# Explicit placement of the split activation window and the split weight pieces in SBUF, with new pools, alignment and gap tiles

A Trainium2 kernel in Tile, reviewed for correctness before it was run.

## The reference

~~~python
import math
import jax, jax.numpy as jnp
from jax import lax
import numpy as np
D_MODEL = 4096
BATCH = 1
SEQ = 256
DEPTH = 1
D_MIX = D_MODEL
D_ATTN = D_MIX // 2
HEAD_DIM = 128
N_HEADS = D_ATTN // HEAD_DIM
D_POOL = D_MIX - D_ATTN
POOL_SIZES = (2, 4, 8, 16)
N_POOL_GROUPS = len(POOL_SIZES)
POOL_GROUP_DIM = D_POOL // N_POOL_GROUPS
DILATED_PATTERNS = ((128, 1), (512, 4), (2048, 16))
Q_BLOCK = 128
EPS = 1e-6
kernel_name = "hybrid_dilated_attn_pool_adaln_block"
def rmsnorm(x, gain):
    xf = x.astype(jnp.float32)
    r = lax.rsqrt(jnp.mean(xf * xf, axis=-1, keepdims=True) + EPS)
    return (xf * r * gain.astype(jnp.float32)).astype(x.dtype)
def alibi_slopes(n_heads):
    return 2.0 ** (-8.0 * jnp.arange(1, n_heads + 1, dtype=jnp.float32) / n_heads)
def dilated_window_attention(q, k, v, window, dilation, slopes):
    B, S, H, E = q.shape
    span = window // dilation
    assert span <= Q_BLOCK
    L = S // dilation
    nb = -(-L // Q_BLOCK)
    Lp = nb * Q_BLOCK
    def to_residue(t):
        return t.reshape(B, L, dilation, H, E).transpose(0, 2, 3, 1, 4)
    z3 = ((0, 0), (0, 0), (0, 0))
    qr = jnp.pad(to_residue(q), z3 + ((0, Lp - L), (0, 0)))
    kr = jnp.pad(to_residue(k), z3 + ((Q_BLOCK, Lp - L), (0, 0)))
    vr = jnp.pad(to_residue(v), z3 + ((Q_BLOCK, Lp - L), (0, 0)))
    qb = qr.reshape(B, dilation, H, nb, Q_BLOCK, E)
    kb = kr.reshape(B, dilation, H, nb + 1, Q_BLOCK, E)
    vb = vr.reshape(B, dilation, H, nb + 1, Q_BLOCK, E)
    kb = jnp.concatenate([kb[:, :, :, :-1], kb[:, :, :, 1:]], axis=-2)
    vb = jnp.concatenate([vb[:, :, :, :-1], vb[:, :, :, 1:]], axis=-2)
    qi = jnp.arange(Q_BLOCK)[:, None]
    ki = jnp.arange(2 * Q_BLOCK)[None, :]
    rel = Q_BLOCK + qi - ki
    key_idx = jnp.arange(nb)[:, None, None] * Q_BLOCK + ki[None] - Q_BLOCK
    valid = (rel >= 0)[None] & (rel <= span)[None] & (key_idx >= 0)
    bias = -slopes[:, None, None] * (rel * dilation).astype(jnp.float32)[None]
    scale = 1.0 / math.sqrt(E)
    s = jnp.einsum('brhnqe,brhnke->brhnqk', qb, kb).astype(jnp.float32) * scale
    s = s + bias[:, None]
    s = jnp.where(valid, s, -jnp.inf)
    lse = jax.nn.logsumexp(s, axis=-1)
    p = jnp.exp(s - lse[..., None])
    o = jnp.einsum('brhnqk,brhnke->brhnqe', p.astype(v.dtype), vb)
    o = o.reshape(B, dilation, H, Lp, E)[:, :, :, :L]
    lse = lse.reshape(B, dilation, H, Lp)[:, :, :, :L]
    o = o.transpose(0, 3, 1, 2, 4).reshape(B, S, H, E)
    lse = lse.transpose(0, 3, 1, 2).reshape(B, S, H)
    return o, lse
def longnet_mixture(q, k, v):
    slopes = alibi_slopes(q.shape[2])
    outs, lses = [], []
    for window, dilation in DILATED_PATTERNS:
        o, lse = dilated_window_attention(q, k, v, window, dilation, slopes)
        outs.append(o)
        lses.append(lse)
    w = jax.nn.softmax(jnp.stack(lses, axis=0), axis=0)
    o = jnp.stack(outs, axis=0).astype(jnp.float32)
    return jnp.sum(w[..., None] * o, axis=0).astype(q.dtype)
def multiscale_pool(u, w_pool, pool_scale):
    B, S, _ = u.shape
    ug = u.reshape(B, S, N_POOL_GROUPS, POOL_GROUP_DIM)
    outs = []
    for g, w in enumerate(POOL_SIZES):
        xg = ug[:, :, g].astype(jnp.float32)
        cs = jnp.pad(jnp.cumsum(xg, axis=1), ((0, 0), (1, 0), (0, 0)))
        lagged = jnp.pad(cs, ((0, 0), (w - 1, 0), (0, 0)))[:, :S]
        count = jnp.minimum(jnp.arange(1, S + 1), w).astype(jnp.float32)[None, :, None]
        pooled = (cs[:, 1:] - lagged) / count - xg
        outs.append(jnp.einsum('bsc,cd->bsd', pooled.astype(u.dtype), w_pool[g]))
    return jnp.concatenate(outs, axis=-1) * pool_scale
def setup_inputs(seed: int = 0) -> dict:
    key = jax.random.key(seed)
    ks = jax.random.split(key, 12)
    f32 = jnp.float32
    x = jax.random.normal(ks[0], (BATCH, SEQ, D_MODEL), f32)
    c = jax.random.normal(ks[1], (BATCH, D_MODEL), f32)
    norm_gain = 1.0 + 0.05 * jax.random.normal(ks[2], (DEPTH, D_MODEL), f32)
    w_ada = jax.random.normal(ks[3], (DEPTH, D_MODEL, 3 * D_MODEL), f32) * D_MODEL ** -0.5
    b_ada = 0.02 * jax.random.normal(ks[4], (DEPTH, 3 * D_MODEL), f32)
    n_in = 4 * D_ATTN + 2 * D_POOL
    w_in = jax.random.normal(ks[5], (DEPTH, D_MODEL, n_in), f32) * D_MODEL ** -0.5
    w_pool = jax.random.normal(ks[6], (DEPTH, N_POOL_GROUPS, POOL_GROUP_DIM, POOL_GROUP_DIM), f32) * POOL_GROUP_DIM ** -0.5
    pool_scale = 0.5 + 0.1 * jax.random.normal(ks[7], (DEPTH, D_POOL), f32)
    w_out = jax.random.normal(ks[8], (DEPTH, D_MIX, D_MODEL), f32) * D_MIX ** -0.5
    final_gain = 1.0 + 0.05 * jax.random.normal(ks[9], (D_MODEL,), f32)
    return {"x": x, "c": c, "norm_gain": norm_gain, "w_ada": w_ada, "b_ada": b_ada,
            "w_in": w_in, "w_pool": w_pool, "pool_scale": pool_scale,
            "w_out": w_out, "final_gain": final_gain}
def reference(x, c, norm_gain, w_ada, b_ada, w_in, w_pool, pool_scale, w_out, final_gain):
    B, S, _ = x.shape
    c_act = jax.nn.silu(c)
    for l in range(DEPTH):
        mod = c_act @ w_ada[l] + b_ada[l]
        shift, scale, gate = jnp.split(mod, 3, axis=-1)
        h = rmsnorm(x, norm_gain[l])
        h = h * (1.0 + scale[:, None, :]) + shift[:, None, :]
        proj = jnp.einsum('bsd,dn->bsn', h, w_in[l])
        q, k, v, g_attn, u_pool, g_pool = jnp.split(
            proj, np.cumsum([D_ATTN, D_ATTN, D_ATTN, D_ATTN, D_POOL]).tolist(), axis=-1)
        q = q.reshape(B, S, N_HEADS, HEAD_DIM)
        k = k.reshape(B, S, N_HEADS, HEAD_DIM)
        v = v.reshape(B, S, N_HEADS, HEAD_DIM)
        y_attn = longnet_mixture(q, k, v).reshape(B, S, D_ATTN) * jax.nn.silu(g_attn)
        y_pool = multiscale_pool(u_pool, w_pool[l], pool_scale[l]) * jax.nn.silu(g_pool)
        y = jnp.concatenate([y_attn, y_pool], axis=-1) @ w_out[l]
        x = x + gate[:, None, :] * y
    return rmsnorm(x, final_gain)
_drawn_inputs = setup_inputs
def setup_inputs(seed=0):
    import zlib
    import numpy as np
    out = dict(_drawn_inputs(seed))
    spreads = {}
    factors = {'b_ada': 3.492}
    for name, (base, spread) in spreads.items():
        noise = np.random.default_rng([zlib.crc32(name.encode()), seed]).standard_normal(out[name].shape)
        drawn = base * np.exp(spread * noise) if base else spread * noise
        out[name] = __import__('jax').numpy.asarray(drawn.astype(out[name].dtype))
    for name, factor in factors.items():
        out[name] = (out[name] * factor).astype(out[name].dtype)
    return out
~~~

## The kernel before

This version passed the check below.

~~~python
from contextlib import ExitStack
import concourse.bass as bass
import concourse.tile as tile
from concourse import mybir
from concourse._compat import with_exitstack
F32 = mybir.dt.float32
F32R = mybir.dt.float32r
AF = mybir.ActivationFunctionType
ALU = mybir.AluOpType
AX = mybir.AxisListType
P = 128
S = 256
NT = S // P
D = 4096
KT = D // P
CH = 512
N_HEADS = 16
HG = 4
NHG = N_HEADS // HG
E = 128
EPS = 1e-6
POOL_SIZES = (2, 4, 8, 16)
PATTERNS = ((128, 1), (512, 4), (2048, 16))
UNITS = (2,) * 16
NU = len(UNITS)
US = [sum(UNITS[:i]) for i in range(NU + 1)]
HB = 2
A0 = 1
WIN = 5
LAG = 2
RATES = (0.8, 0.8, 0.8, 0.5, 0.46, 0.5, 0.5, 0.5, 0.48, 0.5, 0.5, 0.54)
DEPTH = 3
HOLD = 1
EARLY = 4
XSTEP = 0.2
NFLIP = 6
GATE1 = 0.65
GATE2 = 0.79
PIECE = 2
HELD = 6
SPARE = 0
RAWB = 7
WHB = 3
WLB = 3
PSB = 2
PSMB = 4
RAW = PIECE * CH
ADA_COST = 0.728 * PIECE
@with_exitstack
def tile_hybrid_block(
    ctx: ExitStack,
    tc: tile.TileContext,
    x: bass.AP,
    c: bass.AP,
    norm_gain: bass.AP,
    w_ada: bass.AP,
    b_ada: bass.AP,
    w_in: bass.AP,
    w_pool: bass.AP,
    pool_scale: bass.AP,
    w_out: bass.AP,
    final_gain: bass.AP,
    k_ident: bass.AP,
    k_att: bass.AP,
    k_band: bass.AP,
    out: bass.AP,
):
    nc = tc.nc
    PSUM = bass.MemoryType.PSUM
    const = ctx.enter_context(tc.tile_pool(name="const", bufs=1))
    accp = ctx.enter_context(tc.tile_pool(name="accp", bufs=1))
    strm = ctx.enter_context(tc.tile_pool(name="strm", bufs=2))
    def slot_a(shape, dtype=F32):
        return accp.tile(shape, dtype, name="sa", bufs=16)
    def slot_b(shape, dtype=F32):
        return accp.tile(shape, dtype, name="sb", bufs=8)
    ps = ctx.enter_context(tc.tile_pool(name="ps", bufs=PSB, space=PSUM))
    ps_m = ctx.enter_context(tc.tile_pool(name="ps_m", bufs=PSMB, space=PSUM))
    def misc():
        return ps_m.tile([P, CH], F32, name="psm")
    def raw_tile():
        return strm.tile([P, RAW], F32, name="raw", bufs=RAWB)
    x_v = x.rearrange("b (t p) d -> p (b t) d", p=P)
    out_v = out.rearrange("b (t p) d -> p (b t) d", p=P)
    wa_v = w_ada[0].rearrange("(k p) (three d) -> p k three d", p=P, three=3)
    wi_v = w_in[0].rearrange("(k p) n -> p k n", p=P)
    wo_v = w_out[0].rearrange("(k p) n -> p k n", p=P)
    ident = const.tile([P, P], F32, name="ident")
    rows = const.tile([P, P], F32, name="rows")
    rows_b = const.tile([P, P], F32, name="rows_b")
    colA = const.tile([P, P], F32, name="colA")
    colB = const.tile([P, 2 * KT], F32, name="colB")
    ones_m = const.tile([P, P], F32, name="ones_m")
    cact = const.tile([P, KT], F32, name="cact")
    ones = const.tile([P, 1], F32, name="ones")
    gb = const.tile([P, KT], F32, name="gb")
    ssq = const.tile([P, NT, 8], F32, name="ssq")
    rr = const.tile([P, NT], F32, name="rr")
    diag_r = const.tile([P, NT, P], F32, name="diag_r")
    NR = 3 * KT + 16
    nc.sync.dma_start(out=rows[0:KT], in_=c.rearrange("b (k p) -> (b k) p", p=P))
    nc.sync.dma_start(out=ident, in_=k_ident)
    nc.vector.memset(ones, 1.0)
    nc.vector.memset(ones_m, 1.0)
    pt = misc()
    nc.tensor.transpose(out=pt[:, 0:KT], in_=rows[0:KT], identity=ident[0:KT, 0:KT])
    nc.scalar.activation(out=cact, in_=pt[:, 0:KT], func=AF.Silu)
    gainc = colA[:, KT:2 * KT]
    psc = colA[:, 3 * KT:NR]
    def load_columns():
        nc.sync.dma_start(out=rows[KT:2 * KT], in_=norm_gain.rearrange("b (k p) -> (b k) p", p=P))
        nc.sync.dma_start(out=rows[3 * KT:NR], in_=pool_scale.rearrange("b (k p) -> (b k) p", p=P))
        nc.sync.dma_start(out=rows_b[0:2 * KT], in_=b_ada.rearrange("b (k p) -> (b k) p", p=P)[0:2 * KT])
        nc.vector.memset(rows[2 * KT:3 * KT], 0.0)
        pt = misc()
        nc.tensor.transpose(out=pt[:, 0:NR], in_=rows[0:NR], identity=ident[0:NR, 0:NR])
        nc.scalar.copy(out=colA[:, 0:NR], in_=pt[:, 0:NR])
        pt = misc()
        nc.tensor.transpose(out=pt[:, 0:2 * KT], in_=rows_b[0:2 * KT], identity=ident[0:2 * KT, 0:2 * KT])
        nc.vector.tensor_copy(colB, pt[:, 0:2 * KT])
        nc.vector.scalar_tensor_tensor(out=gb, in0=colB[:, KT:2 * KT], scalar=1.0, in1=gainc,
                                       op0=ALU.add, op1=ALU.mult)
    def rms_scale(ss, dst):
        nc.vector.tensor_reduce(out=dst, in_=ss, axis=AX.X, op=ALU.add)
        nc.vector.tensor_scalar(out=dst, in0=dst, scalar1=1.0 / D, scalar2=EPS,
                                op0=ALU.mult, op1=ALU.add)
        nc.scalar.activation(out=dst, in_=dst, func=AF.Sqrt)
        nc.vector.reciprocal(out=dst, in_=dst)
    def ada_acc(acc, rt, kts, width, init=None):
        for i, kt in enumerate(kts):
            r = rt[:, i * width:(i + 1) * width]
            if kt == 0 and init is None:
                nc.vector.tensor_scalar(out=acc, in0=r, scalar1=cact[:, 0:1], scalar2=None, op0=ALU.mult)
            else:
                nc.vector.scalar_tensor_tensor(out=acc, in0=r, scalar=cact[:, kt:kt + 1],
                                               in1=init if kt == 0 else acc,
                                               op0=ALU.mult, op1=ALU.add)
    delayed = []
    def late_work(f, lag=None):
        delayed.append(f)
        while len(delayed) > (HOLD if lag is None else lag):
            delayed.pop(0)()
    def flush_work():
        while delayed:
            delayed.pop(0)()
    def ada_tasks(u, pool):
        w = 2 * UNITS[u] * P
        n = RAW // w
        cs = slice(US[u] * P, US[u + 1] * P)
        acc = []
        tasks = []
        for a in range(0, KT, n):
            kts = list(range(a, min(KT, a + n)))
            def f(kts=kts):
                if not acc:
                    acc.append(pool.tile([P, 2 * HB * P], F32, name="aacc")[:, 0:w])
                rt = raw_tile()
                m = len(kts)
                v = rt[:, 0:m * w].rearrange("p (n s d) -> p n s d", n=m, s=2)
                if m == 1:
                    nc.sync.dma_start(out=v[:, 0], in_=wa_v[:, kts[0], 0:2, cs])
                else:
                    for i in range(2):
                        nc.sync.dma_start(out=v[:, :, i], in_=wa_v[:, kts[0]:kts[-1] + 1, i, cs])
                late_work(lambda: ada_acc(acc[0], rt, kts, w))
            tasks.append(f)
        return acc, tasks
    hs = {}
    htile = {}
    def build_h(u, acc, pool, xT):
        flush_work()
        uk, k0 = UNITS[u], US[u]
        pc = misc()
        for j in range(2 * uk):
            nc.tensor.matmul(pc[:, j:j + 1], lhsT=acc[:, j * P:(j + 1) * P], rhs=ones, start=True, stop=True)
        s12 = strm.tile([P, 2, HB], F32, name="s12")
        ks = slice(k0, k0 + uk)
        nc.vector.tensor_tensor(out=s12[:, 0, 0:uk], in0=pc[:, 0:uk], in1=colB[:, ks], op=ALU.add)
        nc.vector.tensor_tensor(out=s12[:, 1, 0:uk], in0=pc[:, uk:2 * uk], in1=gainc[:, ks], op=ALU.mult)
        nc.vector.tensor_tensor(out=s12[:, 1, 0:uk], in0=s12[:, 1, 0:uk], in1=gb[:, ks], op=ALU.add)
        for a in range(0, uk, 2):
            kk = k0 + a
            if kk % HB == 0:
                htile[kk // HB] = [pool.tile([P, HB, S], F32R, name=n) for n in ("hh", "hl")]
            hh, hl = [v[:, kk % HB:kk % HB + 2] for v in htile[kk // HB]]
            hf = strm.tile([P, 2, S], F32, name="hf")
            for i in range(2):
                nc.scalar.activation(out=hf[:, i], in_=xT[:, kk + i], func=AF.Identity,
                                     scale=s12[:, 1, a + i:a + i + 1], bias=s12[:, 0, a + i:a + i + 1])
            nc.scalar.copy(out=hh, in_=hf)
            nc.vector.tensor_tensor(out=hl, in0=hf, in1=hh.bitcast(F32), op=ALU.subtract)
            for i in range(2):
                hs[kk + i] = (hh[:, i], hl[:, i])
    def split_piece(src, n, spare=False):
        rt = raw_tile()
        v = rt.rearrange("p (k n) -> p k n", n=CH)
        nc.sync.dma_start(out=v[:, 0:n], in_=src)
        if spare:
            wh, wl = [slot_a([P, PIECE, CH], F32R) for _ in range(2)]
        else:
            wh = strm.tile([P, PIECE, CH], F32R, name="wh", bufs=WHB)
            wl = strm.tile([P, PIECE, CH], F32R, name="wl", bufs=WLB)
        nc.scalar.copy(out=wh[:, 0:n], in_=v[:, 0:n])
        nc.vector.tensor_tensor(out=wl[:, 0:n], in0=v[:, 0:n], in1=wh[:, 0:n].bitcast(F32), op=ALU.subtract)
        return wh, wl
    def products(pt, hv, wh, wl, first, last):
        n = len(hv)
        seq = [(t, i, p, wh) for i in range(n) for t in range(NT) for p in range(2)]
        seq += [(t, i, 0, wl) for t in range(NT) for i in range(n)]
        for e, (t, i, p, w) in enumerate(seq):
            started = first and not any(q[0] == t for q in seq[:e])
            ended = last and not any(q[0] == t for q in seq[e + 1:])
            nc.tensor.matmul(pt[t], lhsT=hv[i][p][:, t * P:(t + 1) * P], rhs=w[:, i], start=started, stop=ended)
    chains = []
    pending = []
    hooks = []
    def tick(n):
        for f in hooks:
            f(n)
        for ch in list(chains):
            ch.pop(0)()
            if not ch:
                chains.remove(ch)
        if pending and len(chains) < DEPTH and not (chains and pending[0][0] == "alone"):
            ch = pending.pop(0)
            if ch[0] == "alone":
                ch.pop(0)
            ch.pop(0)()
            if ch:
                chains.append(ch)
    order = []
    for i in range(NHG):
        order += [i, 4 + i, 8 + i, 12 + i]
    for g in range(len(POOL_SIZES)):
        order += [16 + g, 20 + g]
    accs = {}
    def visit(ch, ka, kb):
        pt = ps.tile([P, NT, CH], F32, name="mm")
        npc = -(-(kb - ka) // PIECE)
        szs = [(kb - ka) // npc + (1 if i < (kb - ka) % npc else 0) for i in range(npc)]
        k = ka
        for n in szs:
            wh, wl = split_piece(wi_v[:, k:k + n, ch * CH:(ch + 1) * CH], n)
            hv = [hs[k + i] for i in range(n)]
            products([pt[:, t] for t in range(NT)], hv, wh, wl, k == ka, k + n == kb)
            k += n
            tick(n)
        if ka == 0:
            accs[ch] = (slot_b if 8 <= ch < 16 else slot_a)([P, NT, CH])
            nc.scalar.copy(out=accs[ch], in_=pt)
        else:
            nc.vector.tensor_tensor(out=accs[ch], in0=pt, in1=accs[ch], op=ALU.add)
    def merge(a, b):
        done = 0
        for i, f in enumerate(a):
            f()
            want = min(len(b), len(b) * (i + 1) // len(a))
            while done < want:
                b[done]()
                done += 1
    h_cm = ExitStack()
    ada_cm = ExitStack()
    hp = h_cm.enter_context(tc.tile_pool(name="hp", bufs=WIN, side="right"))
    adap = ada_cm.enter_context(tc.tile_pool(name="ada", bufs=2, side="right"))
    NCH = len(order)
    done = [0] * NCH
    used = [0] * NCH
    with tc.tile_pool(name="xp", bufs=1) as xp:
        xT = xp.tile([P, KT, S], F32, name="xT")
        first = [ada_tasks(u, adap) for u in range(A0)]
        todo = [f for _, t in first for f in t]
        xs = []
        todo.insert(EARLY, load_columns)
        def load_x(q):
            xs.append(slot_b([P, NT, CH]))
            nc.sync.dma_start(out=xs[q], in_=x_v[:, :, q * CH:(q + 1) * CH])
            for t in range(NT):
                junk = strm.tile([P, 2, S], F32, name="hf").rearrange("p a s -> p (a s)")
                nc.scalar.activation(out=junk, in_=xs[q][:, t], func=AF.Square, accum_out=ssq[:, t, q:q + 1])
        def r_ready():
            rms_scale(ssq, rr)
            for t in range(NT):
                nc.vector.tensor_scalar(out=diag_r[:, t], in0=ident, scalar1=rr[:, t:t + 1], scalar2=None,
                                        op0=ALU.mult)
        def flip_x(q):
            for a in range(2):
                px = misc()
                for i in range(2):
                    for t in range(NT):
                        nc.tensor.matmul(px[:, i * S + t * P:i * S + (t + 1) * P],
                                         lhsT=xs[q][:, t, (2 * a + i) * P:(2 * a + i + 1) * P], rhs=diag_r[:, t],
                                         start=True, stop=True)
                dst = xT[:, q * 4 + 2 * a:q * 4 + 2 * a + 2].rearrange("p k t -> p (k t)")
                nc.scalar.copy(out=dst, in_=px)
        nx = 0
        for i, f in enumerate(todo):
            f()
            while i >= EARLY and nx < 8 and (nx + 1) * XSTEP <= (i - EARLY + 1):
                load_x(nx)
                nx += 1
                if nx == 8:
                    r_ready()
                    for q in range(NFLIP):
                        flip_x(q)
        for u in range(A0):
            build_h(u, first[u][0][0], hp, xT)
        for q in range(NFLIP, 8):
            flip_x(q)
        state = {"ready": A0, "built": A0, "cur": ada_tasks(A0, adap), "credit": 0.0, "age": 0}
        def ada_hook(n):
            st = state
            st["credit"] += n * RATES[min(st["built"], len(RATES) - 1)]
            st["age"] += 1
            while st["cur"] and st["cur"][1] and st["credit"] > 0:
                if len(st["cur"][1]) == 1 and min(used) < ((US[st["built"] + 1] - 1) // HB - WIN + 1) * HB:
                    st["credit"] = 0.0
                    break
                st["cur"][1].pop(0)()
                st["credit"] -= ADA_COST
            if st["cur"] and not st["cur"][1]:
                u = st["built"]
                build_h(u, st["cur"][0][0], hp, xT)
                st["built"] += 1
                st["age"] = 0
                st["cur"] = ada_tasks(u + 1, adap) if u + 1 < NU else None
            if st["age"] >= LAG:
                st["ready"] = st["built"]
        hooks.append(ada_hook)
        ptr = 0
        while state["ready"] < NU:
            c = ptr % NCH
            ptr += 1
            ka, kb = done[c], US[state["ready"]]
            if ka < kb:
                done[c] = kb
                visit(order[c], ka, kb)
                used[c] = kb
            else:
                ada_hook(1.0)
        hooks.remove(ada_hook)
    ada_cm.close()
    late = ctx.enter_context(tc.tile_pool(name="late", bufs=1, reuse_waits="tile"))
    attc = late.tile([P, 2, 3 * P], F32, name="attc")
    band = late.tile([P, 4, 2 * P + 16], F32, name="band")
    nc.sync.dma_start(out=attc, in_=k_att)
    nc.sync.dma_start(out=band, in_=k_band)
    yh = [None] * 8
    yl = [None] * 8
    qT = {}
    ydone = [0] * 8
    def transposed(ch, scale):
        stages = []
        for hf in range(HG // 2):
            def f(hf=hf):
                if hf == 0:
                    qT[ch] = late.tile([P, HG, S], F32, name="tq", bufs=3)
                pt = misc()
                for j in range(2):
                    hd = hf * 2 + j
                    for t in range(NT):
                        nc.tensor.transpose(out=pt[:, j * S + t * P:j * S + (t + 1) * P],
                                            in_=accs[ch][:, t, hd * E:(hd + 1) * E], identity=ident)
                nc.scalar.mul(out=qT[ch][:, 2 * hf:2 * hf + 2], in_=pt, mul=scale)
            stages.append(f)
        return stages
    def gating(i):
        sg = accs[12 + i]
        nc.scalar.activation(out=sg, in_=sg, func=AF.Silu)
        yh[i] = slot_a([P, HG, S], F32R)
        yl[i] = slot_a([P, HG, S], F32R)
    def head(i, j):
        v = accs[8 + i]
        sg = accs[12 + i]
        hd = i * HG + j
        hsl = slice(j * E, (j + 1) * E)
        slope = 2.0 ** (-8.0 * (hd + 1) / N_HEADS)
        k = {}
        def scores():
            qt, kt = qT[i], qT[4 + i]
            pt = misc()
            nc.tensor.matmul(pt[:, 0:P], lhsT=qt[:, j, 0:P], rhs=kt[:, j, 0:P], start=True, stop=True)
            nc.tensor.matmul(pt[:, P:3 * P], lhsT=qt[:, j, P:S], rhs=kt[:, j], start=True, stop=True)
            tt = late.tile([P, 3 * P], F32, name="sm", bufs=5)
            nc.vector.scalar_tensor_tensor(out=tt, in0=attc[:, 0], scalar=slope, in1=pt[:, 0:3 * P],
                                           op0=ALU.mult, op1=ALU.subtract)
            st = k["st"] = late.tile([P, 3, 2], F32, name="st", bufs=5)
            pr = k["pr"] = late.tile([P, 3 * P], F32, name="sm", bufs=5)
            for t, sl in ((0, slice(0, P)), (1, slice(P, 3 * P))):
                nc.vector.tensor_reduce(out=st[:, 0, t:t + 1], in_=tt[:, sl], axis=AX.X, op=ALU.min)
                nc.scalar.activation(out=pr[:, sl], in_=tt[:, sl], func=AF.Exp, scale=-1.0, bias=st[:, 0, t:t + 1])
            for t, sl in ((0, slice(0, P)), (1, slice(P, 3 * P))):
                nc.vector.scalar_tensor_tensor(out=pr[:, sl], in0=pr[:, sl], scalar=1.0, in1=attc[:, 1, sl],
                                               op0=ALU.mult, op1=ALU.mult, accum_out=st[:, 1, t:t + 1])
            nc.vector.reciprocal(out=st[:, 2], in_=st[:, 1])
        def flip():
            pt = misc()
            for b in range(3):
                nc.tensor.transpose(out=pt[:, b * P:(b + 1) * P], in_=k["pr"][:, b * P:(b + 1) * P], identity=ident)
            k["prT"] = late.tile([P, 3 * P], F32, name="sm", bufs=5)
            nc.scalar.copy(out=k["prT"], in_=pt[:, 0:3 * P])
        def mix():
            po = misc()
            prT = k["prT"]
            nc.tensor.matmul(po[:, 0:P], lhsT=prT[:, 0:P], rhs=v[:, 0, hsl], start=True, stop=True)
            nc.tensor.matmul(po[:, P:2 * P], lhsT=prT[:, P:2 * P], rhs=v[:, 0, hsl], start=True, stop=False)
            nc.tensor.matmul(po[:, P:2 * P], lhsT=prT[:, 2 * P:3 * P], rhs=v[:, 1, hsl], start=False, stop=True)
            y = k["y"] = late.tile([P, S], F32, name="y", bufs=2).rearrange("p (t e) -> p t e", e=E)
            for t in range(NT):
                nc.vector.scalar_tensor_tensor(out=y[:, t], in0=po[:, t * P:(t + 1) * P],
                                               scalar=k["st"][:, 2, t:t + 1], in1=sg[:, t, hsl],
                                               op0=ALU.mult, op1=ALU.mult)
        def store():
            pt = misc()
            for t in range(NT):
                nc.tensor.transpose(out=pt[:, t * P:(t + 1) * P], in_=k["y"][:, t], identity=ident)
            nc.scalar.copy(out=yh[i][:, j], in_=pt[:, 0:S])
            nc.vector.tensor_tensor(out=yl[i][:, j], in0=pt[:, 0:S], in1=yh[i][:, j].bitcast(F32), op=ALU.subtract)
            ydone[i] += 1
        return [scores, flip, mix, store]
    def pool_mix(g):
        u, gp = accs[16 + g], accs[20 + g]
        k = {}
        stages = []
        def gate_t(a):
            if a == 0:
                k["sg"] = late.tile([P, 4, S], F32, name="tq", bufs=3)
            pt = misc()
            for j in range(2):
                cs = slice((2 * a + j) * P, (2 * a + j + 1) * P)
                for t in range(NT):
                    nc.tensor.transpose(out=pt[:, j * S + t * P:j * S + (t + 1) * P], in_=gp[:, t, cs], identity=ident)
            nc.scalar.activation(out=k["sg"][:, 2 * a:2 * a + 2], in_=pt, func=AF.Silu)
        def band_t(a):
            if a == 0:
                k["ph"] = late.tile([P, 4, S], F32R, name="tq", bufs=3)
                k["pl"] = late.tile([P, 4, S], F32R, name="tq", bufs=3)
            pt = misc()
            for j in range(2):
                cs = slice((2 * a + j) * P, (2 * a + j + 1) * P)
                o = j * S
                nc.tensor.matmul(pt[:, o:o + P], lhsT=u[:, 0, cs], rhs=band[:, g, 0:P], start=True, stop=True)
                nc.tensor.matmul(pt[:, o + P:o + S], lhsT=u[:, 1, cs], rhs=band[:, g, P:S], start=True, stop=False)
                nc.tensor.matmul(pt[:, o + P:o + P + 16], lhsT=u[:, 0, cs], rhs=band[:, g, S:S + 16],
                                 start=False, stop=True)
            c2 = slice(2 * a, 2 * a + 2)
            nc.scalar.copy(out=k["ph"][:, c2], in_=pt)
            nc.vector.tensor_tensor(out=k["pl"][:, c2], in0=pt.rearrange("p (c s) -> p c s", s=S),
                                    in1=k["ph"][:, c2].bitcast(F32), op=ALU.subtract)
        def lin():
            yh[4 + g] = slot_a([P, HG, S], F32R)
            yl[4 + g] = slot_a([P, HG, S], F32R)
            po = [misc(), misc()]
            wv = w_pool[0, g].rearrange("(k p) n -> p k n", p=P)
            w = [split_piece(wv[:, 2 * a:2 * a + 2], 2) for a in range(2)]
            for d in range(4):
                o = po[d // 2][:, (d % 2) * S:(d % 2 + 1) * S]
                ds = slice(d * P, (d + 1) * P)
                for c_ in range(4):
                    wh, wl = w[c_ // 2][0][:, c_ % 2, ds], w[c_ // 2][1][:, c_ % 2, ds]
                    ph, pl = k["ph"][:, c_], k["pl"][:, c_]
                    nc.tensor.matmul(o, lhsT=wh, rhs=ph, start=(c_ == 0), stop=False)
                    nc.tensor.matmul(o, lhsT=wh, rhs=pl, start=False, stop=False)
                    nc.tensor.matmul(o, lhsT=wl, rhs=ph, start=False, stop=(c_ == 3))
            for d in range(4):
                y = late.tile([P, S], F32, name="y", bufs=2)
                nc.vector.scalar_tensor_tensor(out=y, in0=po[d // 2][:, (d % 2) * S:(d % 2 + 1) * S],
                                               scalar=psc[:, g * 4 + d:g * 4 + d + 1],
                                               in1=k["sg"][:, d], op0=ALU.mult, op1=ALU.mult)
                nc.scalar.copy(out=yh[4 + g][:, d], in_=y)
                nc.vector.tensor_tensor(out=yl[4 + g][:, d], in0=y, in1=yh[4 + g][:, d].bitcast(F32), op=ALU.subtract)
                ydone[4 + g] += 1
        def both(f, g_, a):
            f(a)
            g_(a)
        return ["alone", lambda: both(band_t, gate_t, 0), lambda: both(band_t, gate_t, 1), lin]
    gates = {}
    bz = late.tile([P, CH], F32, name="bz")
    nc.gpsimd.memset(bz, 0.0)
    bg_v = b_ada[:, 2 * D:3 * D]
    def gate_tasks(sl, gpool):
        acc = []
        tasks = []
        for a in range(0, KT, PIECE):
            kts = list(range(a, min(KT, a + PIECE)))
            def f(kts=kts):
                if not acc:
                    acc.append(gpool.tile([P, CH], F32, name="gacc", bufs=1))
                    nc.sync.dma_start(out=bz[0:1], in_=bg_v[:, sl * CH:(sl + 1) * CH])
                rt = raw_tile()
                n = len(kts)
                v = rt[:, 0:n * CH].rearrange("p (k n) -> p k n", n=CH)
                nc.sync.dma_start(out=v, in_=wa_v[:, kts[0]:kts[0] + n, 2, sl * CH:(sl + 1) * CH])
                late_work(lambda: ada_acc(acc[0], rt, kts, CH, bz))
            tasks.append(f)
        def fin():
            flush_work()
            pg = misc()
            nc.tensor.matmul(pg, lhsT=ones_m, rhs=acc[0], start=True, stop=True)
            gates[sl] = late.tile([P, CH], F32, name="gt", bufs=6)
            nc.scalar.copy(out=gates[sl], in_=pg)
        tasks.append(fin)
        return tasks
    gate_q = []
    for sl in range(8):
        gate_q += gate_tasks(sl, strm)
    GPS = len(gate_q) // 8
    gst = {"rate": GATE1, "credit": 0.0}
    def gate_hook(n):
        gst["credit"] += gst["rate"] * n / PIECE
        while gate_q and gst["credit"] > 0:
            gate_q.pop(0)()
            gst["credit"] -= 1.0
    hooks.append(gate_hook)
    for c, ch in enumerate(order):
        visit(ch, done[c], KT)
        if ch < 4:
            pending.append(transposed(ch, 1.0 / E ** 0.5))
        elif ch < 8:
            pending.append(transposed(ch, 1.0))
        elif 12 <= ch < 16:
            i = ch - 12
            gating(i)
            pending.extend(head(i, j) for j in range(HG))
        elif ch >= 20:
            pending.append(pool_mix(ch - 20))
    h_cm.close()
    gst["rate"] = GATE2
    fin = ctx.enter_context(tc.tile_pool(name="fin", bufs=1, side="right", reuse_waits="tile"))
    xn = []
    ss2 = const.tile([P, NT, 8], F32, name="ss2")
    r2 = const.tile([P, NT], F32, name="r2")
    fg_v = final_gain.rearrange("(a n) -> a n", a=1)
    def need_gate(n):
        while len(gate_q) > GPS * (7 - n):
            gate_q.pop(0)()
    def prods_of_tile(pt, t, pieces, last):
        seq = []
        for hv, wh, wl in pieces:
            seq += [(hv[i][p], w[:, i]) for i in range(len(hv)) for p, w in ((0, wh), (1, wh), (0, wl))]
        for e, (h, w) in enumerate(seq):
            nc.tensor.matmul(pt[t], lhsT=h[:, t * P:(t + 1) * P], rhs=w, start=False,
                             stop=last and e == len(seq) - 1)
    def finish(t, fg):
        dst = r2[:, t:t + 1]
        rms_scale(ss2[:, t], dst)
        for n in range(8):
            v = xn[n][:, t]
            if n == 7:
                nc.vector.scalar_tensor_tensor(out=v, in0=v, scalar=dst, in1=fg, op0=ALU.mult, op1=ALU.mult)
            elif n % 2 == 0:
                nc.vector.tensor_scalar(out=v, in0=v, scalar1=dst, scalar2=None, op0=ALU.mult)
            else:
                nc.scalar.mul(out=v, in_=v, mul=dst)
            nc.sync.dma_start(out=out_v[:, t, n * CH:(n + 1) * CH], in_=v)
    def out_chunk(n):
        cs = slice(n * CH, (n + 1) * CH)
        if n < 7:
            pw = ps.tile([P, NT, CH], F32, name="mm")
            pt = [pw[:, t] for t in range(NT)]
        else:
            pt = [misc() for t in range(NT)]
        xn.append(slot_b([P, NT, CH]))
        nc.sync.dma_start(out=xn[n], in_=x_v[:, :, cs])
        fg = fin.tile([P, CH], F32, name="fg")
        nc.sync.dma_start(out=fg, in_=fg_v[:, cs].to_broadcast([P, CH]))
        k = 0
        held = []
        while k < KT:
            m = min(PIECE, KT - k)
            if k + 2 * PIECE >= KT > k + PIECE:
                need_gate(n)
            wh, wl = split_piece(wo_v[:, k:k + m, cs], m, n == 7 and KT - HELD * PIECE <= k < KT - SPARE * PIECE)
            while not all(ydone[kk // HG] == HG for kk in range(k, k + m)):
                tick(0)
            yv = [(yh[kk // 4][:, kk % 4], yl[kk // 4][:, kk % 4]) for kk in range(k, k + m)]
            if n == 7 and k + m > KT - HELD * PIECE:
                held.append((yv, wh, wl))
                prods_of_tile(pt, 0, held[-1:], k + m == KT)
            else:
                products(pt, yv, wh, wl, k == 0, k + m == KT)
            k += m
            tick(m)
        xc = xn[n]
        gt = gates[n]
        y = fin.tile([P, NT, CH], F32, name="yo")
        def close(tp):
            w = [P, tp.stop - tp.start, CH]
            src = pw if n < 7 else pt[tp.start].unsqueeze(1)
            nc.vector.tensor_tensor(out=y[:, tp], in0=src, in1=gt.unsqueeze(1).to_broadcast(w), op=ALU.mult)
            nc.vector.tensor_tensor(out=xc[:, tp], in0=y[:, tp], in1=xc[:, tp], op=ALU.add)
            for t in range(tp.start, tp.stop):
                nc.scalar.activation(out=y[:, t], in_=xc[:, t], func=AF.Square, accum_out=ss2[:, t, n:n + 1])
        if n < 7:
            close(slice(0, NT))
            nc.vector.tensor_tensor(out=xc, in0=xc, in1=fg.unsqueeze(1).to_broadcast([P, NT, CH]), op=ALU.mult)
        else:
            nc.scalar.activation(out=r2, in_=ss2[:, :, 6], func=AF.Sqrt)
            for t in range(NT):
                if t > 0:
                    prods_of_tile(pt, t, held, True)
                close(slice(t, t + 1))
                finish(t, fg)
    for n in range(8):
        out_chunk(n)
_INS = ['x', 'c', 'norm_gain', 'w_ada', 'b_ada', 'w_in', 'w_pool', 'pool_scale', 'w_out', 'final_gain']
_OUTS = [((1, 256, 4096), 'float32')]
def shape_constants():
    import numpy as np
    ident = np.eye(P, dtype=np.float32)
    t = np.arange(S)[:, None]
    s = np.arange(S)[None, :]
    cnt = np.zeros((S, S), np.float32)
    for window, dil in PATTERNS:
        cnt += ((t >= s) & (t - s <= window) & ((t - s) % dil == 0)).astype(np.float32)
    dist = np.where(cnt > 0, (t - s).astype(np.float32), np.float32(1e30))
    att = np.zeros((P, 2, 3 * P), np.float32)
    for i, m in enumerate((dist, cnt)):
        att[:, i, 0:P] = m[0:P, 0:P]
        att[:, i, P:] = m[P:, :]
    band = np.zeros((P, len(POOL_SIZES), 2 * P + 16), np.float32)
    for g, w in enumerate(POOL_SIZES):
        ti, to = np.arange(S)[:, None], np.arange(S)[None, :]
        m = ((ti <= to) & (ti > to - w)) / np.minimum(to + 1, w) - (ti == to)
        band[:, g, 0:P] = m[0:P, 0:P]
        band[:, g, P:S] = m[P:, P:]
        band[:, g, S:] = m[0:P, P:P + 16]
    return {"ident": ident, "att": att, "band": band}
def kernel(**inputs):
    import numpy as _np
    import concourse.bacc as _bacc
    import concourse.tile as _tile
    from concourse import mybir as _mybir
    from concourse.bass_utils import run_bass_kernel_spmd as _run
    nc = _bacc.Bacc("TRN2", target_bir_lowering=False, num_devices=1, dynamic_dma_scratch_size=1024)
    arrays, args = {}, []
    for name in _INS:
        a = _np.ascontiguousarray(inputs[name])
        arrays[f"in_{name}_dram"] = a
        args.append(nc.dram_tensor(f"in_{name}_dram", a.shape, _mybir.dt.from_np(a.dtype), kind="ExternalInput").ap())
    for name, a in shape_constants().items():
        arrays[f"in_const_{name}_dram"] = a
        args.append(nc.dram_tensor(f"in_const_{name}_dram", a.shape, _mybir.dt.from_np(a.dtype), kind="ExternalInput").ap())
    for i, (shape, dtype) in enumerate(_OUTS):
        dt = _mybir.dt.from_np(_np.dtype(dtype))
        args.append(nc.dram_tensor(f"out_{i}_dram", shape, dt, kind="ExternalOutput").ap())
    with _tile.TileContext(nc) as tc:
        tile_hybrid_block(tc, *args)
    r = _run(nc, [arrays], core_ids=[0])
    got = tuple(r.results[0][f"out_{i}_dram"] for i in range(len(_OUTS)))
    return got[0]
~~~

## The change

The change fixes where the float32r operands of the big projections sit in SBUF. The five-deep window of `hh`/`hl` tiles gets one name per window position, with the first two positions in a new `low` pool and the rest in `hp`. The three `wh`/`wl` pairs move from `strm` to a new pool `wp`, also with one name per position. Small gap tiles and a 512-byte alignment set the offsets, while the rotation order and the arithmetic stay as they were.

~~~diff
--- before.py
+++ after.py
@@ -43,8 +43,11 @@
 WHB = 3
 WLB = 3
 PSB = 2
 PSMB = 4
+LOW_H = 2
+GAP_H = (0, 32, 0, 64, 192)
+GAP_W = (0, 32, 224)
 RAW = PIECE * CH
 ADA_COST = 0.728 * PIECE
 @with_exitstack
 def tile_hybrid_block(
@@ -67,10 +70,19 @@
 ):
     nc = tc.nc
     PSUM = bass.MemoryType.PSUM
     const = ctx.enter_context(tc.tile_pool(name="const", bufs=1))
+    low = ctx.enter_context(tc.tile_pool(name="low", bufs=1))
     accp = ctx.enter_context(tc.tile_pool(name="accp", bufs=1))
+    wp = ctx.enter_context(tc.tile_pool(name="wp", bufs=1))
     strm = ctx.enter_context(tc.tile_pool(name="strm", bufs=2))
+    placed = set()
+    def placed_tile(pool, shape, name, gap):
+        if name not in placed:
+            placed.add(name)
+            if gap > 0:
+                pool.tile([P, gap // 4], F32, name=name + "_gap")
+        return pool.tile(shape, F32R, name=name, align_bytes=512 if gap == 0 else None)
     def slot_a(shape, dtype=F32):
         return accp.tile(shape, dtype, name="sa", bufs=16)
     def slot_b(shape, dtype=F32):
         return accp.tile(shape, dtype, name="sb", bufs=8)
@@ -180,9 +192,12 @@
         nc.vector.tensor_tensor(out=s12[:, 1, 0:uk], in0=s12[:, 1, 0:uk], in1=gb[:, ks], op=ALU.add)
         for a in range(0, uk, 2):
             kk = k0 + a
             if kk % HB == 0:
-                htile[kk // HB] = [pool.tile([P, HB, S], F32R, name=n) for n in ("hh", "hl")]
+                j = kk // HB % WIN
+                home = low if j < LOW_H else pool
+                htile[kk // HB] = [placed_tile(home, [P, HB, S], f"{n}{j}", GAP_H[j] if n == "hh" else -1)
+                                   for n in ("hh", "hl")]
             hh, hl = [v[:, kk % HB:kk % HB + 2] for v in htile[kk // HB]]
             hf = strm.tile([P, 2, S], F32, name="hf")
             for i in range(2):
                 nc.scalar.activation(out=hf[:, i], in_=xT[:, kk + i], func=AF.Identity,
@@ -190,17 +205,19 @@
             nc.scalar.copy(out=hh, in_=hf)
             nc.vector.tensor_tensor(out=hl, in0=hf, in1=hh.bitcast(F32), op=ALU.subtract)
             for i in range(2):
                 hs[kk + i] = (hh[:, i], hl[:, i])
+    turn = [0]
     def split_piece(src, n, spare=False):
         rt = raw_tile()
         v = rt.rearrange("p (k n) -> p k n", n=CH)
         nc.sync.dma_start(out=v[:, 0:n], in_=src)
         if spare:
             wh, wl = [slot_a([P, PIECE, CH], F32R) for _ in range(2)]
         else:
-            wh = strm.tile([P, PIECE, CH], F32R, name="wh", bufs=WHB)
-            wl = strm.tile([P, PIECE, CH], F32R, name="wl", bufs=WLB)
+            j = turn[0] % WHB
+            turn[0] += 1
+            wh, wl = [placed_tile(wp, [P, PIECE, CH], f"{n}{j}", GAP_W[j] if n == "wh" else -1) for n in ("wh", "wl")]
         nc.scalar.copy(out=wh[:, 0:n], in_=v[:, 0:n])
         nc.vector.tensor_tensor(out=wl[:, 0:n], in0=v[:, 0:n], in1=wh[:, 0:n].bitcast(F32), op=ALU.subtract)
         return wh, wl
     def products(pt, hv, wh, wl, first, last):
~~~

## The check

The check is the build for the chip, then a run in the instruction-level simulator with its race detector on. The run must end, and the outputs must be finite and agree with the reference within bounds. The ways it can end:

A. it passes
B. a data race: two accesses to the same memory (SBUF, PSUM or DRAM) that nothing orders, a PSUM bank conflict among them
C. a semaphore race: a wait that different increments can meet, or an increment or clear that is not ordered with a wait and can change what the wait sees
D. deadlock or hang: instructions wait on each other for ever, whether the build finds the cycle, the simulator stops, or the run times out
E. NaN or inf turns up in an output or on the way
F. wrong values: finite, but they differ from the reference by more than the check allows
G. a read of memory that was never written or still holds another tile's data, or an access out of bounds
H. the build refuses the kernel: no space, an operand or instruction that the hardware rules do not allow, or a check of the builder such as low-precision accumulation
I. the chip stops the program with an error

## The review, before the run

**SBUF space (highest risk).** A tag gets as many slots as its pool's `bufs`, unless the tile call overrides it. The old code relied on this: `pool.tile([P, HB, S], F32R, name=n)` in a pool with `bufs=WIN` gave `hh` and `hl` five slots each.

The new names for `j` from 2 to 4 are `hh2, hl2, hh3, hl3, hh4, hl4`. `home` is `low` only for `j < LOW_H`, so these six go to `hp`. The diff leaves the line `hp = h_cm.enter_context(tc.tile_pool(name="hp", bufs=WIN, side="right"))` unchanged, and `placed_tile` passes no `bufs`. Each position therefore asks for five slots instead of one.

Bytes per partition before the change:
- `const` is about 4320.
- `accp` is 24 × 4096 = 98304.
- `strm` is 28672 + 4096 + 64 + 24576 + 2048 = 59456.
- `hp` is 2 × 5 × 2048 = 20480, and `ada` is 4096.
- `xp` is 32768. `late` is about 43936 and opens after `xp` and `ada` close.
- The peak with `late` and `hp` live is about 226496.

The Trainium skill's page "SBUF — State Buffer" gives 224 KiB active per partition on trn2, which is 229376. `dynamic_dma_scratch_size=1024` also suggests some of that is reserved. The old kernel had only a few KiB to spare.

Bytes per partition after the change:
- `low` is 4 × 2048 + 32 = 8224.
- `wp` is 6 × 4096 + 256 = 24832.
- `strm` falls to 34880.
- `hp` is 6 × 5 × 2048 = 61440, plus up to 5 × 256 for its gap tiles.
- In the `xp` phase: 4320 + 8224 + 98304 + 24832 + 34880 + 32768 + 4096 + 62720 = 270144.
- In the `late` phase: about 277216.

Both exceed 229376 by more than 40 KB. A gentler allocator does not rescue it. Units 2, 7, 12 and their neighbours give each `hp` name three tiles. Capping slots at three still leaves 36864 for `hp`, so the phases need about 244544 and 251616.

With one slot per name, `hp` would be about 12.5 KB and the whole layout would fit, barely. That appears to be the intended budget. The allocation should fail before any instruction runs.

**Window reuse.** `j = kk // HB % WIN` with `HB = 2` and 16 units returns to a position every five units. The guard in `ada_hook` using `min(used)` still holds back the last load until the old position has been consumed. A single-slot `hh0` is thus reused no earlier than one of the five old slots. No new wait cycle appears.

**Weight pieces.** `turn[0] % WHB` gives three positions in rotation, and `WHB == WLB`. Each `wp` name has one slot, matching the old three-slot ring. The `spare` path takes `slot_a` tiles and leaves `turn` alone. Tile orders each overwrite behind the matmuls that read the old piece.

**Gap tiles and alignment.** A gap tile is created once, never written and never read, so no uninitialised read follows. Only a name with gap 0 asks for 512-byte alignment. `gap // 4` is an integer for every nonzero value. Whether `align_bytes` is accepted cannot be seen here; a refusal would also be a build failure.

**Pool lifetime.** `low` and `wp` live to the end. `hp` closes after the last `visit` that reads `hs`. `wp` is opened before the first `split_piece`.

**PSUM, semaphores, numerics.** No PSUM tile, bank, accumulation flag, DMA or operand dtype changes. `hh`, `hl`, `wh` and `wl` keep their shapes and F32R dtype, and the arithmetic is identical.

The least trusted place is the untouched `bufs=WIN` on `hp` under the new per-position names.

Chances: A 6%, B 1%, C 0.5%, D 2%, E 0.5%, F 0.5%, G 1%, H 88%, I 0.5%.

Forecast: H.

## The result

The version was refused by the build.

~~~text
ValueError: Not enough space for pool "hp" with 61.71875 kb per partition, max_allocated=0 in MemoryType.SB. There was 55.34375 kb per partition left
  Pool allocated at kernel.py:280
  line 664, in kernel: tile_hybrid_block(tc, *args)
~~~

## The repair

A later version passed the same check. Against the failing version:

~~~diff
--- before.py
+++ after.py
@@ -80,8 +80,8 @@
         if name not in placed:
             placed.add(name)
             if gap > 0:
-                pool.tile([P, gap // 4], F32, name=name + "_gap")
-        return pool.tile(shape, F32R, name=name, align_bytes=512 if gap == 0 else None)
+                pool.tile([P, gap // 4], F32, name=name + "_gap", bufs=1)
+        return pool.tile(shape, F32R, name=name, bufs=1, align_bytes=512 if gap == 0 else None)
     def slot_a(shape, dtype=F32):
         return accp.tile(shape, dtype, name="sa", bufs=16)
     def slot_b(shape, dtype=F32):
@@ -99,10 +99,10 @@
     wo_v = w_out[0].rearrange("(k p) n -> p k n", p=P)
     ident = const.tile([P, P], F32, name="ident")
     rows = const.tile([P, P], F32, name="rows")
-    rows_b = const.tile([P, P], F32, name="rows_b")
     colA = const.tile([P, P], F32, name="colA")
     colB = const.tile([P, 2 * KT], F32, name="colB")
     ones_m = const.tile([P, P], F32, name="ones_m")
+    rows_b = ones_m
     cact = const.tile([P, KT], F32, name="cact")
     ones = const.tile([P, 1], F32, name="ones")
     gb = const.tile([P, KT], F32, name="gb")
@@ -113,7 +113,6 @@
     nc.sync.dma_start(out=rows[0:KT], in_=c.rearrange("b (k p) -> (b k) p", p=P))
     nc.sync.dma_start(out=ident, in_=k_ident)
     nc.vector.memset(ones, 1.0)
-    nc.vector.memset(ones_m, 1.0)
     pt = misc()
     nc.tensor.transpose(out=pt[:, 0:KT], in_=rows[0:KT], identity=ident[0:KT, 0:KT])
     nc.scalar.activation(out=cact, in_=pt[:, 0:KT], func=AF.Silu)
@@ -130,6 +129,7 @@
         pt = misc()
         nc.tensor.transpose(out=pt[:, 0:2 * KT], in_=rows_b[0:2 * KT], identity=ident[0:2 * KT, 0:2 * KT])
         nc.vector.tensor_copy(colB, pt[:, 0:2 * KT])
+        nc.vector.memset(ones_m, 1.0)
         nc.vector.scalar_tensor_tensor(out=gb, in0=colB[:, KT:2 * KT], scalar=1.0, in1=gainc,
                                        op0=ALU.add, op1=ALU.mult)
     def rms_scale(ss, dst):
~~~

## Which parts matter

Each of these was run through the same check:

- the repair without its part at lines 116 to 116 (from `nc.vector.memset(ones_m, 1.0)`) of the failing version: passed the check
- only the part of the repair at lines 83 to 84 (from `pool.tile([P, gap // 4], F32, name=name + "_gap")`) of the failing version: was refused by the build ("ValueError: Not enough space for pool "late" with 42.90625 kb per partition, max_allocated=0 in MemoryType.SB. There was 42.625 kb per partition left /   Pool allocated at kernel.py:359 /   line 664, in kernel: tile_hybrid_block(tc, *args)")
- the repair without its part at lines 102 to 102 (from `rows_b = const.tile([P, P], F32, name="rows_b")`) of the failing version: was refused by the build ("ValueError: Not enough space for pool "late" with 42.90625 kb per partition, max_allocated=0 in MemoryType.SB. There was 42.625 kb per partition left /   Pool allocated at kernel.py:360 /   line 665, in kernel: tile_hybrid_block(tc, *args)")
- the repair without its part at lines 133 to 133 (from `nc.vector.scalar_tensor_tensor(out=gb, in0=colB[:, KT:2 * KT], scalar=`) of the failing version: read memory that it had not written, or went out of bounds ("RuntimeError: Attempt to read data for sbuf tensor ones_m_80 (id: 10) accessed memory that's partially uninitialized")
- only the part of the repair at lines 106 to 106 (from `cact = const.tile([P, KT], F32, name="cact")`) of the failing version: was refused by the build, as before
- only the part of the repair at lines 116 to 116 (from `nc.vector.memset(ones_m, 1.0)`) of the failing version: was refused by the build, as before

## Why

**The fault.** A name in a pool gets as many slots as the pool's `bufs` unless the tile call says otherwise. The change leaves `hp = h_cm.enter_context(tc.tile_pool(name="hp", bufs=WIN, side="right"))` as it was. Before, that pool held two names, `hh` and `hl`, whose five slots were the window. Now `placed_tile` gives each window position its own name: `hh2`, `hl2`, `hh3`, `hl3`, `hh4` and `hl4` fall into `hp`. Its call, `pool.tile(shape, F32R, name=name, align_bytes=...)`, passes no `bufs`, so the rotation is paid for twice, once in names and once in slots.

**The arithmetic, per partition.** Six names of 2048 bytes plus gap tiles of 64 and 192 bytes make 12544 bytes for one slot each. Five slots make 62720. The tool's 61.71875 kb is 63200 bytes, which leaves 480 over. That 480 fits the slack of one 512-byte alignment in steps of 32 bytes, an inference. The tool found 55.34375 kb, or 56672 bytes, left, so `hp` was short by 6528 bytes. The failure therefore lies in `hp` itself; neither `ada`, `xp` nor `late` is needed to reach it. Pools `low` and `wp` have `bufs=1`, so their new names cost one slot each.

**The part that removes it.** Adding `bufs=1` to both calls in `placed_tile` (lines 83 to 84) gives each name one slot. Run alone, it moved the refusal from `hp` to `late`. The numbers close: 12544 + 480 = 13024, and 56672 − 13024 = 43648 bytes, exactly the 42.625 kb the tool reports left for `late`. This is a cure, since each position holds one tile at a time in the rotation.

**The second shortage.** `late` asks for 42.90625 kb, or 43936 bytes, and is 288 bytes short, because it opens while `hp` is still live. Deleting `rows_b = const.tile([P, P], F32, name="rows_b")` frees 512 bytes and leaves 224 to spare. The run that kept this allocation got the same refusal at `late`, so the deletion, and not the alias alone, gives the space.

**What the sharing then needs.** With its own tile gone, `rows_b = ones_m` supplies the name; alone it was refused as before, and it frees nothing. The shared tile first carries 64 rows of `b_ada`. The moved `nc.vector.memset(ones_m, 1.0)`, after the transpose has read those rows, must restore the ones before `lhsT=ones_m` in the gate tasks. Without it the run read `ones_m` partially uninitialised: the load writes only rows 0 to 63. This line guards the sharing and has no part in the original refusal.

Removing the early `memset` is not needed; the repair passed without that part. Keeping the early one and dropping the late one is not run; by the code it would leave `b_ada` in half of `ones_m`.

**Not settled.** The tiles counted from the code for `const`, `low`, `accp`, `wp` and `strm` sum to 170560 bytes, which would leave 58816 of 229376. The tool reports 2144 fewer. Alignment slack in `low` and `wp` and the DMA scratch are candidates, but nothing printed breaks the figure down. The whole repair without lines 83 to 84 is not run; its 512 bytes could not cover 6528. No run shows whether the chosen gaps bring the placement any benefit.

## On a chip

No program is built, so nothing reaches a chip. The limit is nevertheless real: the counted tiles with `hp` come to 233760 bytes per partition, above the 224 KiB (229376) active on trn2 according to the Trainium skill, page "SBUF — State Buffer". The later 288-byte shortage at `late` rests only on the builder's own accounting.

## The review in hindsight

The review chose the right letter and the right line. The deciding step was to set the unchanged `bufs=WIN` on `hp` against the new per-position names and multiply: 6 × 5 × 2048, plus the gaps times five, gives 62720, within 480 bytes of the tool's figure.

One step is wrong: "With one slot per name, `hp` would be about 12.5 KB and the whole layout would fit, barely." The run with only the `bufs=1` part was refused at `late`, 288 bytes short. The review measured against the full 229376 bytes, although it had itself noted `dynamic_dma_scratch_size=1024`. It also counted nothing for the 512-byte alignments in `low`, `wp` and `hp`. A margin of about 2.3 KB on its own figures called for subtracting both.

It also placed the overflow in the `xp` and `late` phases. Its own sums already exceed the partition when `hp` opens: 170560 + 62720 = 233280.

## What to carry to other kernels

When a rotating buffer is rewritten as one name per position, check the `bufs` of the pool that the names land in, and pass `bufs=1` on the tile call, or every position is multiplied by that pool's `bufs`. Count gap tiles in the same way, since they took slots here although nothing writes them. Recount every later pool that opens while the changed one is live, with alignment slack and reserved space included: a layout that looked about 2 KiB clear was 288 bytes short. If space is won by letting two uses share one tile, restore its contents after the first use has read it.
